# A change to a kernel

A Trainium2 kernel in Tile. Each change is traced through the code before it is run; then its result is given, and at the end why.

## The inputs

From the reference program:

~~~python
D_MODEL = 1024
BATCH = 1
SEQ = 1024
DEPTH = 1
GRID_W = 64
CTX_LEN = 256
HEAD_DIM = 64
A_HEADS = 8
A_KV_HEADS = 2
A_GROUPS = A_HEADS // A_KV_HEADS
B_HEADS = 8
B_KV_HEADS = 2
B_GROUPS = B_HEADS // B_KV_HEADS
WINDOW = 128
BLOCK = 128
ROPE_THETA = 10000.0
D_FF = 2816
CONV_WIDTH = 3
LN_EPS = 1e-5
QK_EPS = 1e-6
N_MOD = 6
DEEPNORM_ALPHA = (2.0 * DEPTH) ** 0.25
DEEPNORM_BETA = (8.0 * DEPTH) ** -0.25
OFF_QA = 0
OFF_KA = OFF_QA + A_HEADS * HEAD_DIM
OFF_VA = OFF_KA + A_KV_HEADS * HEAD_DIM
OFF_QB = OFF_VA + A_KV_HEADS * HEAD_DIM
OFF_KB = OFF_QB + B_HEADS * HEAD_DIM
OFF_VB = OFF_KB + B_KV_HEADS * HEAD_DIM
OFF_GA = OFF_VB + B_KV_HEADS * HEAD_DIM
OFF_GB = OFF_GA + D_MODEL
IN_COLS = OFF_GB + D_MODEL
kernel_name = "hybrid_window_axial_gqa_convffn_dit_layer"
_drawn_inputs = setup_inputs
def setup_inputs(seed: int = 0) -> dict:
    key = jax.random.key(seed)
    ks = jax.random.split(key, 24)
    f32 = jnp.float32
    def normal(k, shape, scale):
        return jax.random.normal(k, shape, f32) * scale
    L = DEPTH
    return {
        "x": normal(ks[0], (BATCH, SEQ, D_MODEL), 1.0),
        "c": normal(ks[1], (BATCH, D_MODEL), 1.0),
        "ctx": normal(ks[2], (BATCH, CTX_LEN, D_MODEL), 1.0),
        "c_ctx": normal(ks[3], (D_MODEL,), 1.0),
        "w_mod": normal(ks[4], (L, D_MODEL, N_MOD * D_MODEL), 0.5 * D_MODEL ** -0.5),
        "b_mod": normal(ks[5], (L, N_MOD * D_MODEL), 0.02),
        "w_in": normal(ks[6], (L, D_MODEL, IN_COLS), D_MODEL ** -0.5),
        "b_in": normal(ks[7], (L, IN_COLS), 0.02),
        "attn_sink": normal(ks[8], (L, A_HEADS), 0.5),
        "q_norm_g": 1.0 + normal(ks[9], (L, HEAD_DIM), 0.05),
        "k_norm_g": 1.0 + normal(ks[10], (L, HEAD_DIM), 0.05),
        "w_branch_a": normal(ks[11], (L, A_HEADS * HEAD_DIM, D_MODEL), (A_HEADS * HEAD_DIM) ** -0.5),
        "w_branch_b": normal(ks[12], (L, B_HEADS * HEAD_DIM, D_MODEL), (B_HEADS * HEAD_DIM) ** -0.5),
        "w_out": normal(ks[13], (L, D_MODEL, D_MODEL), DEEPNORM_BETA * D_MODEL ** -0.5),
        "ln1_g": 1.0 + normal(ks[14], (L, D_MODEL), 0.05),
        "ln1_b": normal(ks[15], (L, D_MODEL), 0.02),
        "w_up": normal(ks[16], (L, D_MODEL, 2 * D_FF), D_MODEL ** -0.5),
        "conv_w": normal(ks[17], (L, CONV_WIDTH, 2 * D_FF), CONV_WIDTH ** -0.5),
        "conv_b": normal(ks[18], (L, 2 * D_FF), 0.02),
        "w_down": normal(ks[19], (L, D_FF, D_MODEL), DEEPNORM_BETA * D_FF ** -0.5),
        "ln2_g": 1.0 + normal(ks[20], (L, D_MODEL), 0.05),
        "ln2_b": normal(ks[21], (L, D_MODEL), 0.02),
    }
def setup_inputs(seed=0):
    import zlib
    import numpy as np
    out = dict(_drawn_inputs(seed))
    spreads = {}
    factors = {'ctx': 8.0,
     'c_ctx': 4.175,
     'b_mod': 6.204,
     'b_in': 8.0,
     'attn_sink': 8.0,
     'q_norm_g': 8.0,
     'k_norm_g': 8.0,
     'w_branch_a': 3.036,
     'ln1_b': 2.857,
     'conv_b': 8.0,
     'ln2_b': 2.756}
    for name, (base, spread) in spreads.items():
        noise = np.random.default_rng([zlib.crc32(name.encode()), seed]).standard_normal(out[name].shape)
        drawn = base * np.exp(spread * noise) if base else spread * noise
        out[name] = jnp.asarray(drawn.astype(out[name].dtype))
    for name, factor in factors.items():
        out[name] = (out[name] * factor).astype(out[name].dtype)
    return out
~~~

## The kernel

This version passes the check below. Parts that the changes do not touch are left out, as marked.

~~~python
from contextlib import ExitStack
import concourse.bass as bass
import concourse.tile as tile
from concourse import mybir
from concourse._compat import with_exitstack
F32 = mybir.dt.float32
R32 = mybir.dt.float32r
AF = mybir.ActivationFunctionType
ALU = mybir.AluOpType
AX = mybir.AxisListType
P = 128
D = 1024
T = 1024
NC = 256
KT = 8
NT = 8
HD = 64
NK = T + NC
FF = 2816
NF = FF // P
GRID = 64
LN_EPS = 1e-5
QK_EPS = 1e-6
ALPHA = 2.0 ** 0.25
HALF = 512
POOL_LO = (), (2, 5, 8)
PLAG = 1
VL = 1
NXT = 17
LAG = 3, 3
FILL_END = 26
XPOS = 2
SPAN = 0.8, 1.0
SPLIT_F = 4
LN1_D = 3500.0, 4500.0, 1500.0, 500.0
LN2_D = 2500.0, 5000.0, 1500.0, 700.0
LN2_S = slice(0, 512), slice(512, 768), slice(768, 1024)
YD = 5000.0, 2200.0
PH = 1, 1
GAP = 1
GLE = "vector", "vector", "vector", "vector"
LN1_S = slice(0, 512), slice(512, 768), slice(768, 1024)
VOFF = 0.0
UHE = "scalar", "scalar"
ULE = "gpsimd", "vector"
WDL = "vector"
GL = "vector"
VSPAN = 1.0
VSC = 0, 1
@with_exitstack
def layer_kernel(
    ctx: ExitStack,
    tc: tile.TileContext,
    xT, ctxT, c_row, cc_row, wmodT, bmod, w_kv, w_qa, w_qb, w_g, b_kv, b_qa, b_qb, b_g,
    sink, qg, kg, w_a, w_b, w_out, ln1, ln2, w_up, conv, convb, w_dn,
    rope_c, rope_s, ident_in, mask_in, out,
):
    nc = tc.nc
    PSUM = bass.MemoryType.PSUM
    def split(src, hi, lo, hi_eng, lo_eng):
        if hi_eng is nc.scalar:
            nc.scalar.copy(hi, src)
        elif hi_eng is nc.gpsimd:
            nc.gpsimd.tensor_scalar(out=hi, in0=src, scalar1=1.0, scalar2=0.0, op0=ALU.mult, op1=ALU.add)
        else:
            hi_eng.tensor_copy(hi, src)
        lo_eng.tensor_tensor(out=lo, in0=src, in1=hi.bitcast(F32), op=ALU.subtract)
    def mm3(ps, a, b, start, stop):
        nc.tensor.matmul(ps, a[0], b[0], start=start, stop=False)
        nc.tensor.matmul(ps, a[0], b[1], start=False, stop=False)
        nc.tensor.matmul(ps, a[1], b[0], start=False, stop=stop)
    const = ctx.enter_context(tc.tile_pool(name="const", bufs=1, side="left"))
    def ctile(shape, dt, name):
        return const.tile(shape, dt, tag=name, name=name)
    ident = ctile([P, P], F32, "ident")
# ... lines 76 to 91 left out
    mhalf = ctile([P, 8], F32, "mhalf")
# ... lines 93 to 95 left out
    hp = tc.alloc_tile_pool(name="hp", bufs=1, side="left", reuse_waits="tile")
    hfree = list(range(19))
    hslot = {}
    def ht(name, shape=(P, T), dt=F32):
        hslot[name] = n = hfree.pop(0)
        return hp.tile(list(shape), dt, tag=f"H{n}", name=name, bufs=1)
    def hput(*names):
        for n in names:
            hfree.append(hslot.pop(n))
    ph1 = tc.alloc_tile_pool(name="ph1", bufs=1, side="right", reuse_waits="tile")
    ps1 = tc.alloc_tile_pool(name="ps1", bufs=8, space=PSUM, reuse_waits="tile")
    def acc_tile(name, dt=F32):
        return ps1.tile([P, 512], dt, tag="acc", name=name)
    ropec = ph1.tile([P, NT, HD], F32, tag="ropec", name="ropec")
    ropes = ph1.tile([P, NT, HD], F32, tag="ropes", name="ropes")
    gcol = ph1.tile([P, 2, HD], F32, tag="gcol", name="gcol")
    def pw(name, shape=(P, 512), dt=F32):
        return ph1.tile(list(shape), dt, tag="pw", name=name, bufs=6)
    def raw(name):
        return ph1.tile([P, 512], F32, tag="raw", name=name, bufs=3)
    def wsplit(wr, nm, le="vector"):
        wh = ph1.tile([P, 512], R32, tag="wp", name=f"wh{nm}", bufs=8)
        wl = ph1.tile([P, 512], R32, tag="wp", name=f"wl{nm}", bufs=8)
        split(wr, wh, wl, nc.scalar, getattr(nc, le))
        return wh, wl
    def bias_tile(src, nm):
        b = ph1.tile([P, 512], F32, tag="bias", name=nm, bufs=2)
        nc.sync.dma_start(b, src.partition_broadcast(P))
        return b
    hTp = tc.alloc_tile_pool(name="hTp", bufs=1, side="right", reuse_waits="tile")
# ... lines 126 to 132 left out
    Q = {}
    acc = [acc_tile(f"q1acc{t}") for t in range(NT)]
    for k in range(KT):
# ... lines 136 to 147 left out
        for j in (0, 1):
            col = j * 8 + k
            junk = ph1.tile([P, D], mybir.dt.bfloat16, tag="junk", name=f"junk{j}_{k}")
# ... lines 151 to 154 left out
        nc.scalar.activation(x, x, AF.Identity, bias=modc[:, k:k + 1], scale=modc[:, 8 + k:9 + k])
        hh = hTp.tile([P, T], R32, tag="hT", name=f"hh{k}", bufs=16)
        hl = hTp.tile([P, T], R32, tag="hT", name=f"hl{k}", bufs=16)
# ... lines 158 to 183 left out
    def bc(ap, H):
        return ap.unsqueeze(1).to_broadcast([P, H, HD])
    def rope(eng, dst, src, H, cs, sn, nm, t1=None, t2=None):
        if t1 is None:
            t1, t2 = pw(f"rt1{nm}"), pw(f"rt2{nm}")
        eng.tensor_tensor(out=t1.rearrange("p (h d) -> p h d", d=HD), in0=src.rearrange("p (h d) -> p h d", d=HD),
                          in1=bc(cs, H), op=ALU.mult)
        sv = src.rearrange("p (h r a f) -> p h r a f", r=2, a=2, f=16)
        tv = t2.rearrange("p (h r a f) -> p h r a f", r=2, a=2, f=16)
        sg = sn.rearrange("p (r a f) -> p r a f", r=2, a=2)
        for a in (0, 1):
            eng.tensor_tensor(out=tv[:, :, :, a, :], in0=sv[:, :, :, 1 - a, :],
                              in1=sg[:, :, a, :].unsqueeze(1).to_broadcast([P, H, 2, 16]), op=ALU.mult)
        eng.tensor_tensor(out=dst, in0=t1, in1=t2, op=ALU.add)
    def gfold(dst, gi, t, eng):
        eng.tensor_tensor(out=dst[:, 0], in0=ropec[:, t], in1=gcol[:, gi], op=ALU.mult)
        sv = ropes[:, t].rearrange("p (r a f) -> p r a f", r=2, a=2)
        gv = gcol[:, gi].rearrange("p (r a f) -> p r a f", r=2, a=2)
        dv = dst[:, 1].rearrange("p (r a f) -> p r a f", r=2, a=2)
        for a in (0, 1):
            eng.tensor_tensor(out=dv[:, :, a, :], in0=sv[:, :, a, :], in1=gv[:, :, 1 - a, :], op=ALU.mult)
    def rms_scale(x3, H, nm, sq):
        nc.scalar.activation(sq.rearrange("p (h d) -> p h d", d=HD), x3, AF.Square)
        ss = ph1.tile([P, 8], F32, tag="ss", name=f"ss{nm}", bufs=4)[:, 0:H]
        nc.vector.tensor_reduce(out=ss, in_=sq.rearrange("p (h d) -> p h d", d=HD), axis=AX.X, op=ALU.add)
        nc.vector.tensor_scalar(out=ss, in0=ss, scalar1=1.0 / HD, scalar2=QK_EPS, op0=ALU.mult, op1=ALU.add)
        nc.gpsimd.tensor_tensor(out=ss, in0=ss, in1=mhalf[:, 0:H], op=ALU.pow)
        return ss
    def rms_apply(x3, H, ss):
        nc.vector.tensor_tensor(out=x3, in0=x3, in1=ss.unsqueeze(2).to_broadcast([P, H, HD]), op=ALU.mult)
    def q_evac(br, t, acc, bias):
        if t % 2 == 0:
            Q[br, t] = ht(f"Q{br}_{t}", (P, 2, 512))
        qq = Q[br, t - t % 2]
        q = qq[:, t % 2]
        if br == 0:
            nc.vector.scalar_tensor_tensor(out=q, in0=acc, scalar=0.125, in1=bias, op0=ALU.mult, op1=ALU.add)
        else:
            nc.vector.tensor_tensor(out=q, in0=acc, in1=bias, op=ALU.add)
    def qtile(br, t):
        return Q[br, t - t % 2][:, t % 2]
    def qpost(br, t):
# ... lines 226 to 228 left out
            def r0():
                rope(nc.gpsimd if t % 3 == 2 else nc.vector, q, q, 8, ropec[:, t], ropes[:, t], f"q0_{t}")
            return [r0]
        st = {}
        def s1():
            st["tb"] = ph1.tile([P, 2, HD], F32, tag="tb", name=f"tbq{t}", bufs=4)
            gfold(st["tb"], 0, t, nc.gpsimd)
            st["ss"] = rms_scale(q3, 8, f"q{t}", pw(f"sqq{t}"))
        def s2():
            rms_apply(q3, 8, st["ss"])
            tb = st["tb"]
            rope(nc.gpsimd if t % 3 == 2 else nc.vector, q, q, 8, tb[:, 0], tb[:, 1], f"q1_{t}")
# ... lines 241 to 245 left out
    KL = [ht(f"KL{h}", dt=R32) for h in range(4)]
    KC = ht("KC", (P, 4, NC), R32)
    VT = [ht(f"VT{t}", (P, 2, 4, P), R32) for t in range(5)]
    bias_kv = bias_tile(b_kv, "bias_kv")
    def kv_post(t, kv):
        st = {}
        kb = kv[:, 128:256].rearrange("p (h d) -> p h d", d=HD)
        def s1():
            vt = VT[t // 2][:, t % 2]
            v3 = kv[:, 256:512].rearrange("p (h d) -> p h d", d=HD)
            nc.scalar.copy(vt[:, :, 0:HD], v3)
            tp = pw(f"ktp{t}")
            st["tp"] = tp = [tp[:, n * P:(n + 1) * P] for n in range(4)]
            st["ss"] = rms_scale(kb, 2, f"k{t}", tp[3])
            if t < NT:
                st["tb"] = ph1.tile([P, 2, HD], F32, tag="tb", name=f"tbk{t}", bufs=4)
                gfold(st["tb"], 1, t, nc.vector)
                rope(nc.vector, kv[:, 0:128], kv[:, 0:128], 2, ropec[:, t], ropes[:, t], f"ka{t}", tp[0], tp[1])
            nc.gpsimd.tensor_tensor(out=vt[:, :, HD:P], in0=v3, in1=vt[:, :, 0:HD].bitcast(F32), op=ALU.subtract)
        def s2():
            rms_apply(kb, 2, st["ss"])
            tp = st["tp"]
            if t < NT:
                tb = st["tb"]
                rope(nc.vector, kv[:, 128:256], kv[:, 128:256], 2, tb[:, 0], tb[:, 1], f"kb{t}", tp[2], tp[3])
            else:
                nc.gpsimd.tensor_tensor(out=kb, in0=kb, in1=bc(gcol[:, 1], 2), op=ALU.mult)
            st["ks"] = ks = pw(f"ks{t}", (P, 4, P), R32)
            k3 = kv[:, 0:256].rearrange("p (h d) -> p h d", d=HD)
            split(k3, ks[:, :, 0:HD], ks[:, :, HD:P], nc.vector, nc.vector)
        def s3():
            ks = st["ks"]
            tr = acc_tile(f"ktr{t}", R32).rearrange("p (h q) -> p h q", h=4)
            for h in range(4):
                nc.tensor.transpose(tr[:, h], ks[:, h], identr)
            if t < NT:
                for h in range(4):
                    nc.scalar.copy(KL[h][:, t * P:(t + 1) * P], tr[:, h])
            else:
                nc.scalar.copy(KC[:, :, (t - NT) * P:(t - NT + 1) * P], tr)
# ... lines 286 to 289 left out
    def prefetch(gi, k):
        nm, src, tiles = groups[gi]
        wr = raw(f"w{nm}{k}")
        nc.sync.dma_start(wr, src[k])
        c = None
        if NT in tiles:
            cx = ph1.tile([P, NC], F32, tag="cx", name=f"cx{k}", bufs=2)
            nc.sync.dma_start(cx, ctxT[k])
            nc.scalar.activation(cx, cx, AF.Identity, bias=modx[:, k:k + 1], scale=modx[:, 8 + k:9 + k])
            c = [ph1.tile([P, NC], R32, tag="ch", name=f"c{a}{k}", bufs=4) for a in "hl"]
            split(cx, *c, nc.vector, nc.vector)
        ready[gi, k] = wsplit(wr, f"{nm}{k}", GLE[gi]), c
# ... lines 302 to 305 left out
    def side_step():
        run = flight + queue[:1]
        del queue[:1]
        flight.clear()
        for t in run:
            t.pop(0)()
            if t:
                flight.append(t)
    order = [(gi, k) for gi in range(4) for k in range(KT)]
    prefetch(0, 0)
    for n, (gi, k) in enumerate(order):
        nm, src, tiles = groups[gi]
# ... lines 318 to 330 left out
        if k == KT - 1:
            for t in tiles:
                if gi < 2:
                    kv = ph1.tile([P, 512], F32, tag="kv", name=f"kv{t}", bufs=6)
                    nc.vector.tensor_tensor(out=kv, in0=acc[t], in1=bias_kv, op=ALU.add)
                    queue.append(kv_post(t, kv))
                else:
                    q_evac(0, t, acc[t], bias_qa)
                    queue.append(qpost(0, t))
        elif n % PH[1] < PH[0]:
            side_step()
    while queue or flight:
        side_step()
    hTp.release()
    ph1.release()
    ps1.release()
    opool = tc.alloc_tile_pool(name="opool", bufs=1, side="right", reuse_waits="tile")
    O = {}
    def otile(br, hf, hl, g):
        key = br, hf, hl, g
        if key not in O:
            O[key] = opool.tile([P, 2, HALF], R32, tag="O", name="O%d%d%d%d" % key, bufs=12)
        return O[key]
    att = tc.alloc_tile_pool(name="att", bufs=1, side="right", reuse_waits="tile")
    ps2 = tc.alloc_tile_pool(name="ps2", bufs=1, space=PSUM, reuse_waits="tile")
    dpool = ctx.enter_context(tc.tile_pool(name="dpool", bufs=1, space=bass.MemoryType.DRAM))
    maskr = att.tile([P, 2, P], R32, tag="mask", name="maskr")
    mtmp = att.tile([P, 2, P], F32, tag="ot", name="mtmp")
    nc.sync.dma_start(mtmp.rearrange("p a b -> p (a b)"), mask_in)
    nc.vector.tensor_copy(maskr, mtmp)
    def pt_tile(name, dt=F32):
        return ps2.tile([P, 512], dt, tag="pt", name=name, bufs=3)
    def s_tile(name):
        return ps2.tile([P, T], F32, tag="s", name=name, bufs=2)
    def p_tile(name):
        return att.tile([P, T], F32, tag="p", name=name, bufs=8)
    def small(name, shape):
        return att.tile(list(shape), F32, tag=name.split("_")[0], name=name,
                        bufs=4)
    class Unit:
        def __init__(self, br, i, g):
            self.br, self.i, self.g = br, i, g
            self.id = f"{br}_{i}_{g}"
            if br == 1:
                self.k0, self.w, self.nc_ = 0, T, 2
                self.kt = list(range(10))
            else:
                w = [j for j in (i - 1, i, i + 1) if 0 <= j < NT]
                self.k0, self.w, self.nc_ = w[0] * P, len(w) * P, 1
                self.kt = w + [8, 9]
            self.pc = {}
        def qprep(self):
            nm = self.id
            q3 = qtile(self.br, self.i)[:, self.g * 256:(self.g + 1) * 256].rearrange("p (h d) -> p h d", d=HD)
            qs = att.tile([P, 4, P], R32, tag="qs", name=f"qs{nm}", bufs=1)
# ... lines 386 to 389 left out
            q1 = att.tile([P, 512], R32, tag="q1", name=f"q1{nm}", bufs=2)
            q2 = att.tile([P, 512], R32, tag="q2", name=f"q2{nm}", bufs=2)
# ... lines 392 to 394 left out
            self.q = q1, q2
        def qk(self, o, h, ks, stop=True):
            hs = slice(h * P, (h + 1) * P)
            nc.tensor.matmul(o, self.q[0][:, hs], ks, start=True, stop=False)
            nc.tensor.matmul(o, self.q[1][:, hs], ks, start=False, stop=stop)
        def begin(self):
            self.nm = small(f"nm_{self.id}", (P, 4))
            self.nml = small(f"nml_{self.id}", (P, 4))
            self.sm = small(f"sm_{self.id}", (P, 4))
            self.other = negsink[:, self.g * 4:self.g * 4 + 4]
        def soft(self, s, p, h, nm, sm):
            nc.scalar.activation(p, s, AF.Exp, bias=nm[:, h:h + 1], accum_out=sm[:, h:h + 1])
# ... lines 407 to 432 left out
        def cxp(self):
            kh = self.br * 2 + self.g
            s = s_tile(f"s{self.id}_x")
            for h in range(4):
                self.qk(s[:, h * NC:(h + 1) * NC], h, KC[:, kh])
            self.other = small(f"nmc_{self.id}", (P, 4))
            self.smc = small(f"smc_{self.id}", (P, 4))
            nc.vector.reduce_max(self.other, s.rearrange("p (a b) -> p a b", a=4), axis=AX.X, negate=True)
            p = p_tile(f"p{self.id}_x")
            for h in range(4):
                self.pc[h, 1] = p[:, h * NC:(h + 1) * NC]
                self.soft(s[:, h * NC:(h + 1) * NC], self.pc[h, 1], h, self.other, self.smc)
        def norm(self):
# ... lines 446 to 460 left out
            dn = dpool.tile([4, P], F32, tag="dn", name=f"dn{self.id}", bufs=4)
            nc.sync.dma_start(dn.rearrange("h q -> q h"), self.sm)
            self.rb = att.tile([P, 2, P], F32, tag="rb", name=f"rb{self.id}", bufs=2)
# ... lines 464 to 466 left out
        def score_steps(self):
            steps = [lambda h=h: self.lat(h) for h in range(4)]
            if self.br:
                steps.insert(0, self.cxp)
            return [self.begin] + steps + [self.norm]
        def pslice(self, h, n):
            if self.br and n >= NT:
                return self.pc[h, 1][:, (n - NT) * P:(n - NT + 1) * P]
            return self.pc[h, 0][:, n * P:(n + 1) * P]
        def value_steps(self):
# ... lines 477 to 479 left out
            def tr_step(n):
# ... lines 481 to 483 left out
                hi = att.tile([P, 512], R32, tag="pth", name=f"pth{nm}_{n}", bufs=4)
                lo = att.tile([P, 512], R32, tag="ptl", name=f"ptl{nm}_{n}", bufs=4)
                pooled = n in POOL_LO[self.br]
                if pooled:
                    rw = att.tile([P, 512], F32, tag="ptr", name=f"prw{nm}_{n}", bufs=2)
# ... lines 489 to 495 left out
            def av_step(n):
                first = self.left == len(kt)
                self.left -= 1
                if first:
                    self.av = ps2.tile([P, 512], F32, tag="av", name=f"av{nm}")
                hi, lo = parts.pop(n)
                v = VT[kt[n] // 2][:, kt[n] % 2, vh]
                nc.tensor.matmul(self.av, v, hi, start=first, stop=False)
                nc.tensor.matmul(self.av, v, lo, start=False, stop=self.left == 0)
            def out_step():
                av = self.av
                up = att.tile([HD, 512], F32, tag="up", name=f"up{nm}", bufs=1)
                nc.scalar.copy(up, av[HD:P])
                ot = att.tile([P, 2, P], F32, tag="ot", name=f"ot{nm}", bufs=1)
                for h in range(2):
                    nc.vector.tensor_tensor(out=ot[h * HD:(h + 1) * HD],
                                            in0=av[0:HD].rearrange("p (a b q) -> p a b q", b=2, q=P)[:, :, h],
                                            in1=up.rearrange("p (a b q) -> p a b q", b=2, q=P)[:, :, h], op=ALU.add)
                nc.gpsimd.tensor_tensor(out=ot, in0=ot, in1=self.rb, op=ALU.mult)
                hf = self.i // 4
                qs = slice((self.i % 4) * P, (self.i % 4 + 1) * P)
                split(ot, otile(self.br, hf, 0, self.g)[:, :, qs], otile(self.br, hf, 1, self.g)[:, :, qs],
                      nc.gpsimd, nc.gpsimd)
            def step(n):
                pooled = tr_step(n)
                clk[0] += 1
                avq.append((self, n, clk[0] + LAG[self.br] + (PLAG if pooled else 0)))
                av_issue()
# ... lines 524 to 527 left out
    clk = [0]
    def av_issue(flush=False):
        while avq:
            u = avq[0][0]
            c = [e for e in avq if e[0] is u and (flush or e[2] <= clk[0])]
            if not c:
                return
            e = min(c, key=lambda e: e[2])
            avq.remove(e)
            u.av_step(e[1])
            if u.left == 0:
                u.out_step()
    bT = {}
    def branch_steps(br, wsrc, halves, wpool, engs):
        steps = []
        w = {}
        def ld(f2, key):
            r = wpool.tile([P, 8, P], F32, tag="wraw", name=f"rwb{br}_{key}", bufs=1)
            nc.sync.dma_start(r, wsrc[f2])
            h = wpool.tile([P, 8, P], R32, tag="whl", name=f"hwb{br}_{key}", bufs=2)
            l = wpool.tile([P, 8, P], R32, tag="whl", name=f"lwb{br}_{key}", bufs=2)
            split(r, h, l, *engs)
            w[f2] = h, l
        def grp(f, hf, mk):
            if (br, f) not in bT:
                bT[br, f] = ht(f"bT{br}_{f}")
            wh, wl = w[f // 2]
            ps = mk(f"b{br}_{f}_{hf}")
            for j in range(4):
                k = (f % 2) * 4 + j
                a = O[br, hf, 0, j // 2][:, j % 2], O[br, hf, 1, j // 2][:, j % 2]
                mm3(ps, (wh[:, k], wl[:, k]), a, j == 0, j == 3)
            nc.scalar.copy(bT[br, f][:, hf * HALF:(hf + 1) * HALF], ps)
        for f2 in range(4):
            steps.append(lambda f2=f2: ld(f2, f"{f2}_{halves[0]}"))
            for f in (2 * f2, 2 * f2 + 1):
                for hf in halves:
                    steps.append(lambda f=f, hf=hf: grp(f, hf, pt_tile))
        return steps
    def done(br, i, g):
        if g and i % 2:
            hput(f"Q{br}_{i - 1}")
        if g and i == NT - 1:
            hput(f"KL{br * 2}", f"KL{br * 2 + 1}")
# ... lines 572 to 577 left out
    for u in range(nu + 1):
        vs = []
        while vq and (vq[0] <= u - VL or vq[0] >= 16 or u >= 17):
            vs += units[vq.pop(0)].value_steps()
        ss = []
        if u < nu:
            ss = units[u].score_steps()
            if u + 2 < nu:
                ss.append(units[u + 2].qprep)
        if u == 18:
            fill += branch_steps(0, w_a, (0, 1), att, (nc.gpsimd, nc.gpsimd))
        nf = 0
        if u >= 18:
            nf = -(-len(fill) // (FILL_END - u)) if u < FILL_END else len(fill)
        fs = [fill.pop(0) for _ in range(nf)]
        tot = max(len(vs), len(ss), 1)
        seq = []
        for lst, of, sp in ((ss, 0.0, SPAN[u >= 17]), (vs, VOFF, VSPAN), (fs, 0.0, 1.0)):
            for n, st_ in enumerate(lst):
                seq.append((of + sp * (n + 0.5) / len(lst), st_))
        for _, st_ in sorted(seq, key=lambda e: e[0]):
            st_()
        if u < nu:
            vq.append(u)
            done(units[u].br, units[u].i, units[u].g)
    av_issue(True)
    hput("KC", *[f"VT{t}" for t in range(5)])
    for st_ in branch_steps(1, w_b, (0, 1), att, (nc.scalar, nc.vector)):
        st_()
    ps2.release()
    att.release()
    post = tc.alloc_tile_pool(name="post", bufs=1, side="left", reuse_waits="tile")
    ps3 = tc.alloc_tile_pool(name="ps3", bufs=1, space=PSUM, reuse_waits="tile")
    opool.release()
    za = tc.alloc_tile_pool(name="za", bufs=1, side="right", reuse_waits="tile")
    def ta(name, dt=F32):
        return za.tile([P, T], dt, tag="A", name=name, bufs=8)
    def tz(name, dt=F32):
        return za.tile([P, T], dt, tag="Z", name=name, bufs=8)
    def tm(name, dt=F32, w=T):
        return post.tile([P, w], dt, tag="m", name=name, bufs=4)
    def big(name):
        return ps3.tile([P, T], F32, tag="big", name=name, bufs=3)
    def sml(name, w=512):
        return ps3.tile([P, w], F32, tag="sml", name=name, bufs=2)
    def weight(src, nm, n, tag="w", he=None, le=None, bufs=4, rtag="raw", rbufs=2):
        r = post.tile([P, n, P], F32, tag=rtag, name=f"r{nm}", bufs=rbufs)
        nc.sync.dma_start(r, src)
        h = post.tile([P, n, P], R32, tag=tag, name=f"h{nm}", bufs=bufs)
        l = post.tile([P, n, P], R32, tag=tag, name=f"l{nm}", bufs=bufs)
        split(r, h, l, he or nc.gpsimd, le or nc.gpsimd)
        return h, l
    def hsl(hf):
        return slice(hf * HALF, (hf + 1) * HALF)
    def gemm(ps, w, a, n, halves=(0, 1), hook=None):
        for k in range(n):
            for hf in halves:
                s = hsl(hf)
                mm3(ps[:, s], (w[0][:, k], w[1][:, k]), (a[k][0][:, s], a[k][1][:, s]), k == 0, k == n - 1)
                if hook:
                    hook()
    hg = []
    for k in range(KT):
        x = tm(f"xg{k}")
        nc.sync.dma_start(x, xT[k])
        nc.scalar.activation(x, x, AF.Identity, bias=modc[:, k:k + 1], scale=modc[:, 8 + k:9 + k])
        mk = tz if k < 4 else ta
        h, l = mk(f"gh{k}", R32), mk(f"gl{k}", R32)
        split(x, h, l, nc.vector, nc.vector)
        hg.append((h, l))
    csb = tm("csb")
    nc.sync.dma_start(csb, c_row.partition_broadcast(P))
    nc.scalar.activation(csb, csb, AF.Silu)
    late = list(range(16, 48))
    def mods(n):
        for _ in range(min(n, len(late))):
            col = late.pop(0)
            w = tm(f"wml{col}")
            nc.sync.dma_start(w, wmodT[col])
            nc.vector.tensor_tensor_reduce(out=w, in0=w, in1=csb, scale=1.0, scalar=bmc[:, col:col + 1],
                                           op0=ALU.mult, op1=ALU.add, accum_out=modc[:, col:col + 1])
    mrg = []
    for f in range(KT):
        gw = [(weight(w_g[br * 8 + f], f"wg{br}_{f}", 8), big(f"g{br}_{f}")) for br in (0, 1)]
        if f == 0:
            for k in range(KT):
                for w, ps in gw:
                    for hf in (0, 1):
                        mm3(ps[:, hsl(hf)], (w[0][:, k], w[1][:, k]), (hg[k][0][:, hsl(hf)], hg[k][1][:, hsl(hf)]),
                            k == 0, k == KT - 1)
        for br, (w, ps) in enumerate(gw):
            if f:
                gemm(ps, w, hg, 8)
            sg = tm(f"sg{br}_{f}")
            nc.scalar.activation(sg, ps, AF.Sigmoid, bias=bgc[:, br * 8 + f:br * 8 + f + 1])
            nc.vector.tensor_tensor(out=bT[br, f], in0=bT[br, f], in1=sg, op=ALU.mult)
        m = bT[0, f]
        nc.vector.tensor_tensor(out=m, in0=m, in1=bT[1, f], op=ALU.add)
        mh, ml = ht(f"mh{f}", dt=R32), ht(f"ml{f}", dt=R32)
        split(m, mh, ml, nc.vector, nc.vector)
        hput(f"bT0_{f}", f"bT1_{f}")
# ... lines 679 to 685 left out
    def tiny(name):
        return post.tile([P, 8], F32, tag="tiny", name=name, bufs=6)
    def bcast_row(cols, n, nm):
        dg = tm(f"dg{nm}", w=HALF).rearrange("p (a b) -> p a b", b=P)
        nc.vector.tensor_tensor(out=dg[:, 0:n], in0=ident.unsqueeze(1).to_broadcast([P, n, P]),
                                in1=cols.unsqueeze(2).to_broadcast([P, n, P]), op=ALU.mult)
        ps = sml(f"bc{nm}")
        nc.tensor.matmul(ps[:, 0:n * P], onesf, dg[:, 0:n].rearrange("p a b -> p (a b)"), start=True, stop=True)
        return ps[:, 0:n * P]
    sqs = []
    def ln_flush():
        while sqs:
            sqs.pop(0)()
    def ln_add(zf, zs, zq, s, first, nm, qe, se):
        w = s.stop - s.start
        ln_flush()
        if first:
            nc.scalar.activation(zq[:, s], zf[:, s], AF.Square)
            nc.gpsimd.tensor_scalar(out=zs[:, s], in0=zf[:, s], scalar1=1.0, scalar2=0.0, op0=ALU.mult, op1=ALU.add)
            return
        q = tm(f"sq{nm}", w=w)
        nc.scalar.activation(q, zf[:, s], AF.Square)
        se.tensor_tensor(out=zs[:, s], in0=zs[:, s], in1=zf[:, s], op=ALU.add)
        sqs.append(lambda: qe.tensor_tensor(out=zq[:, s], in0=zq[:, s], in1=q, op=ALU.add))
    pend = []
    clock = [0.0]
    def tick(n):
        clock[0] += n
        while pend and clock[0] >= pend[0][0]:
            d, fn = pend.pop(0)
            clock[0] -= d
            fn()
        if not pend:
            clock[0] = 0.0
    def drain(keep=0):
        while len(pend) > keep:
            pend.pop(0)[1]()
            clock[0] = 0.0
    def ln_steps(z, zs, zq, s, nm, emit, first, gap, gap2, each):
        w = s.stop - s.start
        n = w // P
        mv, m2, rs, mr = (tiny(f"{a}{nm}") for a in ("mv", "m2", "rs", "mr"))
        bcs = []
        def stats():
            ln_flush()
            st = sml(f"st{nm}")
            for t in range(n):
                ts = slice(s.start + t * P, s.start + (t + 1) * P)
                nc.tensor.matmul(st[:, t:t + 1], zs[:, ts], onec, start=True, stop=True)
                nc.tensor.matmul(st[:, n + t:n + t + 1], zq[:, ts], onec, start=True, stop=True)
            nc.vector.tensor_scalar(out=mv[:, 0:2 * n], in0=st[:, 0:2 * n], scalar1=1.0 / D, scalar2=None,
                                    op0=ALU.mult)
            nc.vector.tensor_tensor(out=m2[:, 0:n], in0=mv[:, 0:n], in1=mv[:, 0:n], op=ALU.mult)
            nc.vector.scalar_tensor_tensor(out=rs[:, 0:n], in0=mv[:, n:2 * n], scalar=LN_EPS, in1=m2[:, 0:n],
                                           op0=ALU.add, op1=ALU.subtract)
            nc.gpsimd.tensor_tensor(out=rs[:, 0:n], in0=rs[:, 0:n], in1=mhalf[:, 0:n], op=ALU.pow)
            nc.vector.tensor_tensor(out=mr[:, 0:n], in0=mv[:, 0:n], in1=rs[:, 0:n], op=ALU.mult)
        def cast():
            for a, c in (("r", rs), ("m", mr)):
                o = post.tile([P, HALF], F32, tag="mrs", name=f"{a}b{nm}", bufs=2)[:, 0:w]
                nc.scalar.copy(o, bcast_row(c[:, 0:n], n, f"{a}{nm}"))
                bcs.append(o)
        def apply(f):
            zf = z[f][:, s]
            nc.vector.tensor_tensor(out=zf, in0=zf, in1=bcs[0], op=ALU.mult)
            e = nc.gpsimd if f % 2 else nc.vector
            e.tensor_tensor(out=zf, in0=zf, in1=bcs[1], op=ALU.subtract)
            emit(f, s)
        return [(first, stats), (gap, cast)] + [(gap2 if f == 0 else each, lambda f=f: apply(f)) for f in range(KT)]
    z = [None] * KT
    zs, zq = tm("zs1"), tm("zq1")
    full = slice(0, T)
    wts = {}
    def wout_start(f):
        wts[f] = weight(w_out[f], f"wo{f}", 8, tag="w" if f < SPLIT_F + 2 else "wd", he=nc.scalar, le=nc.vector)
        z[f] = tz(f"z{f}")
        nc.sync.dma_start(z[f], xT[f])
        nc.gpsimd.tensor_scalar(out=z[f], in0=z[f], scalar1=ALPHA, scalar2=0.0, op0=ALU.mult, op1=ALU.add)
    def wout_z(f, s, ps):
        nc.vector.scalar_tensor_tensor(out=z[f][:, s], in0=ps, scalar=modc[:, 16 + f:17 + f], in1=z[f][:, s],
                                       op0=ALU.mult, op1=ALU.add)
        ln_add(z[f], zs, zq, s, f == 0, f"a{f}_{s.start}", nc.vector if f >= SPLIT_F else nc.gpsimd, nc.gpsimd)
    for f in range(SPLIT_F):
        wout_start(f)
        ps = big(f"y{f}")
# ... lines 771 to 775 left out
    def emit1(f, s):
        w = s.stop - s.start
        if s.start == 0:
            h2n.append((ht(f"h2h{f}", dt=R32), ht(f"h2l{f}", dt=R32)))
        t = tm(f"h2t{f}_{s.start}", w=w)
        nc.scalar.activation(t, z[f][:, s], AF.Identity, bias=lnx[:, 8 + f:9 + f], scale=lnx[:, f:f + 1])
        split(t, h2n[f][0][:, s], h2n[f][1][:, s], nc.vector, nc.vector if f % 2 else nc.gpsimd)
    def mm_ticked(o, w, a, s, n=KT):
        for k in range(n):
            mm3(o, (w[0][:, k], w[1][:, k]), (a[k][0][:, s], a[k][1][:, s]), k == 0, k == n - 1)
            tick((s.stop - s.start) / 0.8)
    hput(*[f"m{a}{f}" for f in range(KT) for a in "hl"])
    for si, s in enumerate(LN1_S):
# ... lines 789 to 797 left out
    def up_start(j, gv, tag="w"):
        if (j, gv) not in ups:
            w = weight(w_up[2 * j + gv], f"wu{gv}_{j}", 8, tag=tag, he=getattr(nc, UHE[gv]), le=getattr(nc, ULE[gv]))
            ups[j, gv] = big(f"u{gv}_{j}"), w, set()
        return ups[j, gv]
    def up_mm(j, gv, slices):
        ps, w, done = up_start(j, gv)
        for s in slices:
            if s.start not in done:
                mm_ticked(ps[:, s], w, h2n, s)
                done.add(s.start)
    def zscale(f):
        if f % 2:
            nc.gpsimd.tensor_scalar(out=z[f], in0=z[f], scalar1=lnx[:, 16 + f:17 + f],
                                    scalar2=lnx[:, 24 + f:25 + f], op0=ALU.mult, op1=ALU.add)
        else:
            nc.scalar.activation(z[f], z[f], AF.Identity, bias=lnx[:, 24 + f:25 + f], scale=lnx[:, 16 + f:17 + f])
# ... lines 815 to 832 left out
    def wd_load(j, tag):
        wdn[j] = weight(w_dn[j], f"wd{j}", 8, tag=tag, he=nc.scalar, le=getattr(nc, WDL), rtag="rawd", rbufs=1)
    def y_mm(ps, f, js, s, start, stop):
        for n, j in enumerate(js):
            mm3(ps, (wdn[j][0][:, f], wdn[j][1][:, f]), (gts[j][0][:, s], gts[j][1][:, s]), start and n == 0,
                stop and n == len(js) - 1)
    def accum(f, s, ps):
        nc.vector.scalar_tensor_tensor(out=z[f][:, s], in0=ps, scalar=modc[:, 40 + f:41 + f], in1=z[f][:, s],
                                       op0=ALU.mult, op1=ALU.add)
    def chunk(f, hf, js):
        ps = sml(f"y{js[0]}_{f}_{hf}")
        y_mm(ps, f, js, hsl(hf), True, True)
        accum(f, hsl(hf), ps)
    for j, gv in ((0, 0), (0, 1), (1, 0)):
        up_start(j, gv, "wd" if j else "w")
    for si, s in enumerate(LN1_S):
# ... lines 849 to 867 left out
    zs2, zq2 = tm("zs2"), tm("zq2")
    def emit2(f, s):
        w = s.stop - s.start
        t = ht(f"of{f}_{s.start}", (P, w))
        hput(f"of{f}_{s.start}")
        nc.scalar.activation(t, z[f][:, s], AF.Identity, bias=ln2c[:, 8 + f:9 + f], scale=ln2c[:, f:f + 1])
        nc.sync.dma_start(out[f][:, s], t)
    js = list(range(NF - 4, NF))
    hput(*[f"h2{a}{f}" for f in range(KT) for a in "hl"])
    ps3.release()
    ps4 = tc.alloc_tile_pool(name="ps4", bufs=1, space=PSUM, reuse_waits="tile")
    def sml(name, w=512):
        return ps4.tile([P, w], F32, tag="sml", name=name, bufs=8)
    for si, s in enumerate(LN2_S):
        w = s.stop - s.start
        for f in range(KT):
            o = sml(f"yl{f}_{s.start}")[:, 0:w]
            y_mm(o, f, js, s, True, True)
            accum(f, s, o)
            ln_add(z[f], zs2, zq2, s, f == 0, f"b{f}_{s.start}", nc.vector, nc.gpsimd)
            tick(len(js) * w / 0.8)
        pend += ln_steps(z, zs2, zq2, s, f"b{si}", emit2, *LN2_D)
    drain()
    ps4.release()
    za.release()
    post.release()
    hp.release()
def _arrange(i):
    import numpy as np
    def A(a):
        return np.ascontiguousarray(a)
    x = np.asarray(i["x"])[0]
    ctx = np.asarray(i["ctx"])[0]
    w_mod = np.asarray(i["w_mod"])[0]
    w_in = np.asarray(i["w_in"])[0]
    b_in = np.asarray(i["b_in"])[0]
    w_up = np.asarray(i["w_up"])[0]
    w_dn = np.asarray(i["w_down"])[0]
# ... lines 906 to 908 left out
    def col(v):
        return np.asarray(v).reshape(-1, P).T
    def tiles(w):
        k, n = w.shape
        return w.reshape(k // P, P, n // P, P).transpose(2, 1, 0, 3)
    def pair(w):
        t = tiles(w)
        return t.reshape(4, 2, P, 4, P).transpose(0, 2, 1, 3, 4).reshape(4, P, 8, P)
# ... lines 917 to 928 left out
    big = np.float32(-(2.0 ** 100))
    mask = np.concatenate([np.where(ki >= qi, np.float32(0), big), np.where(ki <= qi, np.float32(0), big)], 1)
    a = dict(
# ... lines 932 to 940 left out
        w_g=A(tiles(w_in[:, 1536:])),
# ... lines 942 to 945 left out
        sink=A(np.asarray(i["attn_sink"])[0]),
        qg=A(np.asarray(i["q_norm_g"])[0]),
        kg=A(np.asarray(i["k_norm_g"])[0]),
        w_a=A(pair(np.asarray(i["w_branch_a"])[0])),
        w_b=A(pair(np.asarray(i["w_branch_b"])[0])),
        w_out=A(tiles(np.asarray(i["w_out"])[0])),
        ln1=A(np.concatenate([col(np.asarray(i["ln1_g"])[0]), col(np.asarray(i["ln1_b"])[0])], 1)),
        ln2=A(np.concatenate([col(np.asarray(i["ln2_g"])[0]), col(np.asarray(i["ln2_b"])[0])], 1)),
        w_up=A(up),
        conv=A(cw.reshape(3, 2 * NF, P).transpose(2, 1, 0)),
        convb=A(col(np.asarray(i["conv_b"])[0])),
        w_dn=A(dn),
        rope_c=A(cs.reshape(NT, P, HD).transpose(1, 0, 2)),
        rope_s=A(sn.reshape(NT, P, HD).transpose(1, 0, 2)),
        ident_in=np.eye(P, dtype=np.float32),
        mask_in=A(mask),
    )
    return a
def kernel(**inputs):
    import numpy as _np
    import concourse.bacc as _bacc
    import concourse.tile as _tile
    from concourse import mybir as _mybir
    from concourse.bass_utils import run_bass_kernel_spmd as _run
    nc = _bacc.Bacc("TRN2", target_bir_lowering=False, num_devices=1)
    arrays, args = {}, {}
    for name, a in _arrange(inputs).items():
        arrays[f"in_{name}_dram"] = a
        args[name] = nc.dram_tensor(f"in_{name}_dram", a.shape, _mybir.dt.from_np(a.dtype), kind="ExternalInput").ap()
    out = nc.dram_tensor("out_0_dram", (KT, P, T), _mybir.dt.float32, kind="ExternalOutput").ap()
    with _tile.TileContext(nc) as tc:
        layer_kernel(tc, out=out, **args)
    r = _run(nc, [arrays], core_ids=[0])
    got = _np.asarray(r.results[0]["out_0_dram"])
    return _np.ascontiguousarray(got.reshape(D, T).T).reshape(1, T, D)
~~~

## The check

Each version is built for the chip and then run in the instruction-level simulator with its race detector on. The run must end, and the outputs must be finite and agree with the reference within bounds. A version can fail by a data race, a semaphore race, a deadlock, NaN or inf, wrong values, a read of memory that it has not written, or a refusal by the build. The simulator fills memory that was never written with NaN and refuses most reads of bytes that still belong to an earlier tile. Tile gives a tile its slot at its first write; tiles of one tag take their slots in the order in which the code first writes them, while other ready work may be reordered; a deadlock over slots is found when the kernel is built. The race detector takes semaphore waits and drains, with what follows from them, as order. Queue order serves between TensorE's matmuls and transposes, except in the row-tile case below; on another engine it does not order a compute instruction's write after an earlier compute instruction's read, whatever the distance. It also counts as data races, when nothing orders them, two engines on one PSUM bank and 32-partition quadrant, reads included; two matmuls from different row tiles of one tiling mode into one bank and quadrant; and two Pool instructions in which different Q7 cores both read or both write the same 16 partitions, the cores being counted from each operand's start partition. A wait on an engine's compute instruction covers its earlier compute instructions. Most reads of SBUF or PSUM bytes last written under another tensor's name are refused, padding included.

## Change 1, to the kernel above

~~~diff
--- before.py
+++ after.py
@@ -32,11 +32,19 @@
 XPOS = 2
 SPAN = 0.8, 1.0
 SPLIT_F = 4
-LN1_D = 3500.0, 4500.0, 1500.0, 500.0
-LN2_D = 2500.0, 5000.0, 1500.0, 700.0
+LN1_D = 3500.0, 3000.0, 1000.0, 700.0
+LN2_D = 2500.0, 4000.0, 1500.0, 700.0
 LN2_S = slice(0, 512), slice(512, 768), slice(768, 1024)
 YD = 5000.0, 2200.0
 PH = 1, 1
+YE = 6
+OTP = (0, 0), (1, 0)
+OTO = (0, 0), (0, 1), (1, 0), (1, 1)
+OTK = 4
+OTA = 1
+OTB = 2
+PSO = 6, 7, 4, 5, 0, 1, 2, 3
+LN2_P = 1, 2, 2
 GAP = 1
 GLE = "vector", "vector", "vector", "vector"
 LN1_S = slice(0, 512), slice(512, 768), slice(768, 1024)
@@ -52,7 +60,7 @@
     ctx: ExitStack,
     tc: tile.TileContext,
     xT, ctxT, c_row, cc_row, wmodT, bmod, w_kv, w_qa, w_qb, w_g, b_kv, b_qa, b_qb, b_g,
-    sink, qg, kg, w_a, w_b, w_out, ln1, ln2, w_up, conv, convb, w_dn,
+    sink, qg, kg, w_a, w_b, w_out, ln1, ln2, ln2_row, w_up, conv, convb, w_dn,
     rope_c, rope_s, ident_in, mask_in, out,
 ):
     nc = tc.nc
@@ -344,7 +352,7 @@
     hTp.release()
     ph1.release()
     ps1.release()
-    opool = tc.alloc_tile_pool(name="opool", bufs=1, side="right", reuse_waits="tile")
+    opool = tc.alloc_tile_pool(name="opool", bufs=1, side="left", reuse_waits="tile")
     O = {}
     def otile(br, hf, hl, g):
         key = br, hf, hl, g
@@ -538,7 +546,7 @@
             if u.left == 0:
                 u.out_step()
     bT = {}
-    def branch_steps(br, wsrc, halves, wpool, engs):
+    def branch_steps(br, wsrc, halves, wpool, engs, f2s=range(4)):
         steps = []
         w = {}
         def ld(f2, key):
@@ -558,7 +566,7 @@
                 a = O[br, hf, 0, j // 2][:, j % 2], O[br, hf, 1, j // 2][:, j % 2]
                 mm3(ps, (wh[:, k], wl[:, k]), a, j == 0, j == 3)
             nc.scalar.copy(bT[br, f][:, hf * HALF:(hf + 1) * HALF], ps)
-        for f2 in range(4):
+        for f2 in f2s:
             steps.append(lambda f2=f2: ld(f2, f"{f2}_{halves[0]}"))
             for f in (2 * f2, 2 * f2 + 1):
                 for hf in halves:
@@ -584,6 +592,9 @@
             ss = units[u].score_steps()
             if u + 2 < nu:
                 ss.append(units[u + 2].qprep)
+        if u == 31:
+            first = branch_steps(1, w_b, (0, 1), att, (nc.gpsimd, nc.gpsimd), (0,))
+            first[0]()
         if u == 18:
             fill += branch_steps(0, w_a, (0, 1), att, (nc.gpsimd, nc.gpsimd))
         nf = 0
@@ -602,14 +613,13 @@
             done(units[u].br, units[u].i, units[u].g)
     av_issue(True)
     hput("KC", *[f"VT{t}" for t in range(5)])
-    for st_ in branch_steps(1, w_b, (0, 1), att, (nc.scalar, nc.vector)):
+    for st_ in first[1:]:
         st_()
     ps2.release()
     att.release()
-    post = tc.alloc_tile_pool(name="post", bufs=1, side="left", reuse_waits="tile")
+    za = tc.alloc_tile_pool(name="za", bufs=1, side="right", reuse_waits="tile")
+    wq = tc.alloc_tile_pool(name="wq", bufs=1, side="right", reuse_waits="tile")
     ps3 = tc.alloc_tile_pool(name="ps3", bufs=1, space=PSUM, reuse_waits="tile")
-    opool.release()
-    za = tc.alloc_tile_pool(name="za", bufs=1, side="right", reuse_waits="tile")
     def ta(name, dt=F32):
         return za.tile([P, T], dt, tag="A", name=name, bufs=8)
     def tz(name, dt=F32):
@@ -621,30 +631,53 @@
     def sml(name, w=512):
         return ps3.tile([P, w], F32, tag="sml", name=name, bufs=2)
     def weight(src, nm, n, tag="w", he=None, le=None, bufs=4, rtag="raw", rbufs=2):
-        r = post.tile([P, n, P], F32, tag=rtag, name=f"r{nm}", bufs=rbufs)
+        if rtag:
+            r = post.tile([P, n, P], F32, tag=rtag, name=f"r{nm}", bufs=rbufs)
+        else:
+            r = ht(f"r{nm}", (P, n, P))
+            hput(f"r{nm}")
         nc.sync.dma_start(r, src)
-        h = post.tile([P, n, P], R32, tag=tag, name=f"h{nm}", bufs=bufs)
-        l = post.tile([P, n, P], R32, tag=tag, name=f"l{nm}", bufs=bufs)
+        pool = wq if tag == "w" else post
+        h = pool.tile([P, n, P], R32, tag=tag, name=f"h{nm}", bufs=bufs)
+        l = pool.tile([P, n, P], R32, tag=tag, name=f"l{nm}", bufs=bufs)
         split(r, h, l, he or nc.gpsimd, le or nc.gpsimd)
         return h, l
     def hsl(hf):
         return slice(hf * HALF, (hf + 1) * HALF)
-    def gemm(ps, w, a, n, halves=(0, 1), hook=None):
+    def gemm(ps, w, a, n, halves=(0, 1)):
         for k in range(n):
             for hf in halves:
                 s = hsl(hf)
                 mm3(ps[:, s], (w[0][:, k], w[1][:, k]), (a[k][0][:, s], a[k][1][:, s]), k == 0, k == n - 1)
-                if hook:
-                    hook()
     hg = []
-    for k in range(KT):
-        x = tm(f"xg{k}")
+    def hgate(k):
+        x = ht(f"xg{k}")
+        hput(f"xg{k}")
         nc.sync.dma_start(x, xT[k])
         nc.scalar.activation(x, x, AF.Identity, bias=modc[:, k:k + 1], scale=modc[:, 8 + k:9 + k])
         mk = tz if k < 4 else ta
         h, l = mk(f"gh{k}", R32), mk(f"gl{k}", R32)
         split(x, h, l, nc.vector, nc.vector)
         hg.append((h, l))
+    wb = {f2: weight(w_b[f2], f"wb{f2}", 8, he=nc.scalar, le=nc.vector, rtag=None) for f2 in (1, 2)}
+    for f in range(2, KT):
+        bT[1, f] = ht(f"bT1_{f}")
+        w = wb[f // 2]
+        ps = big(f"b1_{f}")
+        for j in range(4):
+            k = (f % 2) * 4 + j
+            for hf in (0, 1):
+                a = O[1, hf, 0, j // 2][:, j % 2], O[1, hf, 1, j // 2][:, j % 2]
+                mm3(ps[:, hsl(hf)], (w[0][:, k], w[1][:, k]), a, j == 0, j == 3)
+        nc.scalar.copy(bT[1, f], ps)
+        for k in range(len(hg), min(len(hg) + 2, KT)):
+            hgate(k)
+        if f == 3:
+            wb[3] = weight(w_b[3], "wb3", 8, he=nc.scalar, le=nc.vector, rtag=None)
+        if f == 5:
+            gw0 = weight(w_g[0], "wg0_0", 8, he=nc.scalar, le=nc.vector, rtag=None)
+    opool.release()
+    post = tc.alloc_tile_pool(name="post", bufs=1, side="left", reuse_waits="tile")
     csb = tm("csb")
     nc.sync.dma_start(csb, c_row.partition_broadcast(P))
     nc.scalar.activation(csb, csb, AF.Silu)
@@ -658,16 +691,10 @@
                                            op0=ALU.mult, op1=ALU.add, accum_out=modc[:, col:col + 1])
     mrg = []
     for f in range(KT):
-        gw = [(weight(w_g[br * 8 + f], f"wg{br}_{f}", 8), big(f"g{br}_{f}")) for br in (0, 1)]
-        if f == 0:
-            for k in range(KT):
-                for w, ps in gw:
-                    for hf in (0, 1):
-                        mm3(ps[:, hsl(hf)], (w[0][:, k], w[1][:, k]), (hg[k][0][:, hsl(hf)], hg[k][1][:, hsl(hf)]),
-                            k == 0, k == KT - 1)
-        for br, (w, ps) in enumerate(gw):
-            if f:
-                gemm(ps, w, hg, 8)
+        for br in (0, 1):
+            w = gw0 if f + br == 0 else weight(w_g[br * 8 + f], f"wg{br}_{f}", 8)
+            ps = big(f"g{br}_{f}")
+            gemm(ps, w, hg, 8)
             sg = tm(f"sg{br}_{f}")
             nc.scalar.activation(sg, ps, AF.Sigmoid, bias=bgc[:, br * 8 + f:br * 8 + f + 1])
             nc.vector.tensor_tensor(out=bT[br, f], in0=bT[br, f], in1=sg, op=ALU.mult)
@@ -721,7 +748,7 @@
         while len(pend) > keep:
             pend.pop(0)[1]()
             clock[0] = 0.0
-    def ln_steps(z, zs, zq, s, nm, emit, first, gap, gap2, each):
+    def ln_steps(z, zs, zq, s, nm, emit, first, gap, gap2, each, pm=2):
         w = s.stop - s.start
         n = w // P
         mv, m2, rs, mr = (tiny(f"{a}{nm}") for a in ("mv", "m2", "rs", "mr"))
@@ -748,7 +775,7 @@
         def apply(f):
             zf = z[f][:, s]
             nc.vector.tensor_tensor(out=zf, in0=zf, in1=bcs[0], op=ALU.mult)
-            e = nc.gpsimd if f % 2 else nc.vector
+            e = nc.vector if (f + 1) % pm else nc.gpsimd
             e.tensor_tensor(out=zf, in0=zf, in1=bcs[1], op=ALU.subtract)
             emit(f, s)
         return [(first, stats), (gap, cast)] + [(gap2 if f == 0 else each, lambda f=f: apply(f)) for f in range(KT)]
@@ -874,21 +901,86 @@
         nc.sync.dma_start(out[f][:, s], t)
     js = list(range(NF - 4, NF))
     hput(*[f"h2{a}{f}" for f in range(KT) for a in "hl"])
+    lnr = ht("lnr", (P, 2, HALF)), ht("lnr2", (P, 2, HALF))
+    for a in (0, 1):
+        nc.sync.dma_start(lnr[a], ln2_row[a].partition_broadcast(P))
     ps3.release()
     ps4 = tc.alloc_tile_pool(name="ps4", bufs=1, space=PSUM, reuse_waits="tile")
-    def sml(name, w=512):
-        return ps4.tile([P, w], F32, tag="sml", name=name, bufs=8)
-    for si, s in enumerate(LN2_S):
+    ring = list(PSO)
+    def sml(name, w=512, keep=False):
+        n = ring.pop(0)
+        if not keep:
+            ring.append(n)
+        return ps4.tile([P, w], F32, tag=f"r{n}", name=name)
+    for n in range(8):
+        ps4.tile([P, 512], F32, tag=f"r{n}", name=f"r{n}")
+    def y_first(f):
+        o = sml(f"yl{f}_0")[:, LN2_S[0]]
+        y_mm(o, f, js[:-1], LN2_S[0], True, False)
+        return o
+    early = {f: y_first(f) for f in range(YE)}
+    for si, s in enumerate(LN2_S[:-1]):
         w = s.stop - s.start
         for f in range(KT):
-            o = sml(f"yl{f}_{s.start}")[:, 0:w]
-            y_mm(o, f, js, s, True, True)
+            if si == 0 and f in early:
+                o = early[f]
+                y_mm(o, f, js[-1:], s, False, True)
+            else:
+                o = sml(f"yl{f}_{s.start}")[:, 0:w]
+                y_mm(o, f, js, s, True, True)
             accum(f, s, o)
             ln_add(z[f], zs2, zq2, s, f == 0, f"b{f}_{s.start}", nc.vector, nc.gpsimd)
             tick(len(js) * w / 0.8)
-        pend += ln_steps(z, zs2, zq2, s, f"b{si}", emit2, *LN2_D)
+        pend += ln_steps(z, zs2, zq2, s, f"b{si}", emit2, *LN2_D, LN2_P[si])
+    s = LN2_S[-1]
+    w = s.stop - s.start
+    nt = w // P
+    zt = []
+    bst = post.tile([P, nt, 2, 6], F32, tag="bst", name="bst")
+    mv = post.tile([P, nt, 2], F32, tag="bmv", name="bmv")
+    nm = post.tile([P, nt], F32, tag="bnm", name="bnm")
+    def tok(f):
+        if f % 4 == 0:
+            zt.append([sml(f"zt{f}_{t}", keep=True) for t in range(nt)])
+        for t in range(nt):
+            nc.tensor.transpose(zt[-1][t][:, (f % 4) * P:(f % 4 + 1) * P],
+                                z[f][:, s.start + t * P:s.start + (t + 1) * P], ident)
+            if f % 4 == 3:
+                nc.vector.bn_stats(out=bst[:, t, f // 4], in_=zt[-1][t])
+    for f in range(KT):
+        o = sml(f"yl{f}_{s.start}")[:, 0:w]
+        y_mm(o, f, js, s, True, True)
+        accum(f, s, o)
+        tick(len(js) * w / 0.8)
+        if f:
+            tok(f - 1)
+    tok(KT - 1)
+    for t in range(nt):
+        nc.vector.bn_aggr(out=mv[:, t], in_=bst[:, t].rearrange("p a b -> p (a b)"))
+    nc.vector.tensor_scalar(out=mv[:, :, 1], in0=mv[:, :, 1], scalar1=LN_EPS, scalar2=None, op0=ALU.add)
+    nc.gpsimd.tensor_tensor(out=mv[:, :, 1], in0=mv[:, :, 1], in1=mhalf[:, 0:nt], op=ALU.pow)
+    nc.vector.scalar_tensor_tensor(out=nm, in0=mv[:, :, 0], scalar=-1.0, in1=mv[:, :, 1], op0=ALU.mult, op1=ALU.mult)
+    ot = {}
+    def last(t, a):
+        o = ot[t, a]
+        nc.vector.tensor_tensor(out=o, in0=o, in1=lnr[0][:, a], op=ALU.mult)
+        e = nc.gpsimd if (t, a) in OTP else nc.vector
+        e.tensor_tensor(out=o, in0=o, in1=lnr[1][:, a], op=ALU.add)
+        ts = slice(s.start + t * P, s.start + (t + 1) * P)
+        nc.sync.dma_start(out[4 * a:4 * a + 4, :, ts].rearrange("f p q -> p f q"),
+                          o.rearrange("p (f q) -> p f q", q=P))
+    drain(OTK)
+    for n in OTO:
+        t, a = n
+        o = ot[n] = ht(f"ot{t}_{a}", (P, HALF))
+        nc.scalar.activation(o, zt[a][t], AF.Identity, bias=nm[:, t:t + 1], scale=mv[:, t, 1:2])
+        drain(max(len(pend) - OTA, 0))
+    for t, a in OTO:
+        last(t, a)
+        drain(max(len(pend) - OTB, 0))
     drain()
     ps4.release()
+    wq.release()
     za.release()
     post.release()
     hp.release()
@@ -951,6 +1043,7 @@
         w_out=A(tiles(np.asarray(i["w_out"])[0])),
         ln1=A(np.concatenate([col(np.asarray(i["ln1_g"])[0]), col(np.asarray(i["ln1_b"])[0])], 1)),
         ln2=A(np.concatenate([col(np.asarray(i["ln2_g"])[0]), col(np.asarray(i["ln2_b"])[0])], 1)),
+        ln2_row=A(np.stack([np.asarray(i["ln2_g"])[0], np.asarray(i["ln2_b"])[0]])).reshape(2, 2, HALF),
         w_up=A(up),
         conv=A(cw.reshape(3, 2 * NF, P).transpose(2, 1, 0)),
         convb=A(col(np.asarray(i["conv_b"])[0])),
@@ -961,8 +1054,15 @@
         mask_in=A(mask),
     )
     return a
+def _assemble(got):
+    import numpy as np
+    got = np.asarray(got)
+    s = LN2_S[-1].start
+    r = np.empty((T, KT, P), got.dtype)
+    r[:s] = got[:, :, :s].transpose(2, 0, 1)
+    r[s:] = got[:, :, s:].reshape(KT, P, -1, P).transpose(2, 1, 0, 3).reshape(T - s, KT, P)
+    return r.reshape(1, T, D)
 def kernel(**inputs):
-    import numpy as _np
     import concourse.bacc as _bacc
     import concourse.tile as _tile
     from concourse import mybir as _mybir
@@ -976,5 +1076,4 @@
     with _tile.TileContext(nc) as tc:
         layer_kernel(tc, out=out, **args)
     r = _run(nc, [arrays], core_ids=[0])
-    got = _np.asarray(r.results[0]["out_0_dram"])
-    return _np.ascontiguousarray(got.reshape(D, T).T).reshape(1, T, D)
+    return _assemble(r.results[0]["out_0_dram"])
~~~

### Trace

1. Hunks in order.
   - Constants: LN1_D and LN2_D retimed. YE, OTP, OTO, OTK, OTA, OTB, PSO and LN2_P are new.
   - Signature: `ln2_row` added. `opool` moves to the left side.
   - `branch_steps` gains `f2s`; at `u == 31` it makes `first` and runs its load. Only f2=0 stays in `att`/`ps2`.
   - `za` and the new `wq` sit on the right; `post` comes after `opool.release()`.
   - `weight` may stage through an H slot, and tag "w" lives in `wq`. `hgate` stages x in H slots.
   - Branch-b groups f=2..7 run in `big`. Gate loop simplified with `gw0`. `ln_steps` gains `pm`.
   - Tail: `lnr`, PSUM tags r0..r7, early y groups, token-major last slice with `bn_stats`, transposed output DMA, `_assemble`.

2. Pool stack order. Left: const, hp, opool; `opool.release()` then `post`, then `post.release()` and `hp.release()`. Right: att is released, then za, wq; the end has `wq.release()` before `za.release()`. Nesting holds on both sides.

3. Does the overlap of opool, za and wq fit? hp is 19×4096 = 77824; O is 12×4096 = 49152; A and Z are 65536; "w" is 4×4096 = 16384. Sum 208896 plus const. Const lines are partly unprinted, so a bound is needed from the first phase, which builds: ropec/ropes/gcol 4608, pw 12288, raw 6144, wp 16384, bias 4096, junk 2048, ss 128, tb 2048, cx 2048, ch 4096, kv 12288 = 66176; hTp 65536; hp 77824. That is 209536 plus the same const. The new peak is 640 bytes smaller.

4. Late phase: post shows raw 8192, wd 16384, rawd 4096, m 16384, tiny 192, mrs 4096; wq 16384; za 65536; hp 77824; sum 209088. The new bst is 96 bytes, and bmv and bnm are padded to 32 each: 209248, still below 209536. Tags in left-out lines are unknown, but growth is only 160 bytes.

5. Is `first` bound and its load safe? The loads use `wraw` (1) and `whl` (2), last used by the w_a fill. `FILL_END - u` empties fill by u=25, so all its readers precede u=31 in code. `first[1:]` makes bT1_0 and bT1_1 after KC and VT are put back. Closed.

6. "w" slots: wb1 and wb2 take four. wb3 is written after f=2,3 read wb1; `gw0` after f=4,5 read wb2; the next gate weight follows the f=6,7 reads of wb3. Each waiting tile depends only on earlier code, so there is no cycle. `gw0` loads w_g[0], which is index br*8+f for f+br=0.

7. H slots: 8 bT0 tiles are held, then bT1 grows to 8, leaving 3. `hgate` does `ht` then `hput` at once; could another tile take the slot before x is read? The put goes to the list's end and no `ht` call comes before the split finishes; a later tile on that tag waits for x's readers. The mh/ml pair needs 2 of 3 free. hgate trips: f=2 makes k 0,1; f=3 makes 2,3; f=5 makes 6,7, so `hg` has 8, with gh/gl filling Z with 8 and A with 8.

8. Is `post` used before it exists? Up to `opool.release()` the calls use `rtag=None`, tag "w", `ht`, `tz`, `ta` and `big`; none touches post. `tm("csb")` follows it. O readers in f=2..7 precede the release.

9. PSUM ring. Could an early accumulation share a tag with another tile? `y_first` for f 0..5 takes 6,7,4,5,0,1; ring becomes 2,3,6,7,4,5,0,1. Each runs three js with `stop=False`, start on the first only; the rest goes in with `start=False`. f=6 and f=7 take r2 and r3, so no early bank is restarted before its accum. A pending callback taking `sml` there would break it: up matmuls read all of h2n, so the LN1 stats and casts have been consumed by then, though lines 849 to 867 are partly unseen. The eight placeholder tiles are never written, and so take no slot.

10. Slice 1: ticks are 4·256/0.8 = 1280. Stats fires at f=1, cast at f=5 (7680−2500 exceeds 4000), applies start at f=6. Each `sml` is consumed in the same function. In the last slice `keep=True` removes two tags at tok(0), two at tok(4), leaving four rotating. No kept tag is handed out again.

11. Token tiles: four fp32 transposes into one bank, each at its own 128 columns. The Trainium skill says that a starting matmul clears bits, not data, over the zero region, so earlier columns survive. `bn_stats` reads all 512 only at f%4==3. z[f] in columns 768..1023 is final after `accum(f, s, o)`, and applies touch only earlier slices.

12. Statistics: bst is [P,2,2,6], aggregated from 12 to mean and variance over 1024. eps is added, pow −0.5 runs on Pool over SBUF, nm = −mean·rstd. The activation gives zt·rstd+nm from PSUM on ScalarE. Scalar and Vector both read the zt banks: the activation depends on mv, which follows the `bn_stats`. Legal and ordered.

13. `lnr` is written by DMA before any use; `ln2_row` (2,2,512) gives gain and bias with halves a, matching zt[a]. At least 16 H slots are free after the h2 tiles are put, enough for 2 lnr, 4 ot and the `of` tiles.

14. `_assemble` reshapes to [f,p,t,q] and transposes (2,1,0,3), giving token t·128+p. First part: transpose(2,0,1). Both are right, and `emit2` never writes columns from 768.

15. Pending steps: `sqs` left from slice 1 is popped by `ln_flush` in its stats. mrs (2) is rewritten only after apply 7 of slice 0 by pend order; tiny (6) reuses mv and m2 of slice 0 after their reads. `pm=1` sends every subtract to Pool on SBUF. Final `drain()` empties pend. Shadowed `nm`, `s`, `w` and `ot` are parameters or locals in the closures that use those names.

16. Weighing: no fault follows from the printed lines. The riskiest access is the early accumulation across reused PSUM tags, closed by `ring.append(n)` with f=6,7 taking r2 and r3. Remaining doubt is in space margins and unseen lines. The forecast is a pass.

Verdict before the run: it passes the check (chance of passing: 84 in 100).

### Result

The version passed the check.

## Why change 1 passed

A near version deadlocked:

~~~text
DeadlockException: Deadlock detected!
Tile zt4_1_14265 (needed by I-14267, InstMatmult from kernel.py::937) is waiting for a slot of tag 'r3' of pool 'ps4' (bufs=1); all of that tag's slots are held by zt0_0_14175.
Tile yl6_768_14268 (needed by I-14269, InstMatmult from kernel.py::72) is waiting for a slot of tag 'r4' of pool 'ps4' (bufs=1); all of that tag's slots are held by zt0_1_14176.
If the tiles on a line above must be live at the same time, raise bufs= for their tag or give some of them another tag.
  line 1058, in kernel: with _tile.TileContext(nc) as tc:
~~~

From that version to this one (the hunks that bear on the fault; one other is left out):

~~~diff
--- before.py
+++ after.py
@@ -903,9 +908,13 @@
     ps4 = tc.alloc_tile_pool(name="ps4", bufs=1, space=PSUM, reuse_waits="tile")
     ring = list(PSO)
-    def sml(name, w=512):
-        ring.append(ring.pop(0))
-        return ps4.tile([P, w], F32, tag=f"r{ring[-1]}", name=name)
+    def sml(name, w=512, keep=False):
+        n = ring.pop(0)
+        if not keep:
+            ring.append(n)
+        return ps4.tile([P, w], F32, tag=f"r{n}", name=name)
+    for n in range(8):
+        ps4.tile([P, 512], F32, tag=f"r{n}", name=f"r{n}")
     def y_first(f):
-        o = sml(f"yl{f}_0")
+        o = sml(f"yl{f}_0")[:, LN2_S[0]]
         y_mm(o, f, js[:-1], LN2_S[0], True, False)
         return o
@@ -933,5 +942,5 @@
     def tok(f):
         if f % 4 == 0:
-            zt.append([sml(f"zt{f}_{t}") for t in range(nt)])
+            zt.append([sml(f"zt{f}_{t}", keep=True) for t in range(nt)])
         for t in range(nt):
             nc.tensor.transpose(zt[-1][t][:, (f % 4) * P:(f % 4 + 1) * P],
@@ -952,14 +961,23 @@
     nc.gpsimd.tensor_tensor(out=mv[:, :, 1], in0=mv[:, :, 1], in1=mhalf[:, 0:nt], op=ALU.pow)
     nc.vector.scalar_tensor_tensor(out=nm, in0=mv[:, :, 0], scalar=-1.0, in1=mv[:, :, 1], op0=ALU.mult, op1=ALU.mult)
+    ot = {}
+    def last(t, a):
+        o = ot[t, a]
+        nc.vector.tensor_tensor(out=o, in0=o, in1=lnr[0][:, a], op=ALU.mult)
+        e = nc.gpsimd if (t, a) in OTP else nc.vector
+        e.tensor_tensor(out=o, in0=o, in1=lnr[1][:, a], op=ALU.add)
+        ts = slice(s.start + t * P, s.start + (t + 1) * P)
+        nc.sync.dma_start(out[4 * a:4 * a + 4, :, ts].rearrange("f p q -> p f q"),
+                          o.rearrange("p (f q) -> p f q", q=P))
+    drain(OTK)
+    for n in OTO:
+        t, a = n
+        o = ot[n] = ht(f"ot{t}_{a}", (P, HALF))
+        nc.scalar.activation(o, zt[a][t], AF.Identity, bias=nm[:, t:t + 1], scale=mv[:, t, 1:2])
+        drain(max(len(pend) - OTA, 0))
+    for t, a in OTO:
+        last(t, a)
+        drain(max(len(pend) - OTB, 0))
     drain()
-    for t in range(nt):
-        for a in (0, 1):
-            o = ht(f"ot{t}_{a}", (P, HALF))
-            nc.scalar.activation(o, zt[a][t], AF.Identity, bias=nm[:, t:t + 1], scale=mv[:, t, 1:2])
-            nc.vector.tensor_tensor(out=o, in0=o, in1=lnr[0][:, a], op=ALU.mult)
-            e = nc.gpsimd if a else nc.vector
-            e.tensor_tensor(out=o, in0=o, in1=lnr[1][:, a], op=ALU.add)
-            ts = slice(s.start + t * P, s.start + (t + 1) * P)
-            nc.sync.dma_start(out[4 * a:4 * a + 4, :, ts].rearrange("f p q -> p f q"), o.rearrange("p (f q) -> p f q", q=P))
     ps4.release()
     wq.release()
~~~

The place that could most easily break is the last slice's token tiles. `zt[0]` is written from `tok(0)` on, and its last reader is `nc.scalar.activation(o, zt[a][t], ...)`. That reader needs `nm` and `mv`, which need `bn_stats` of the second pair `zt[1]`. All four banks must therefore be live together while `yl` tiles and pending callbacks keep drawing from the same ring.

The near version's `ring.append(ring.pop(0))` put every tag back. From `zt0_0` the calls run zt0_0, zt0_1, yl2, yl3, yl4, one callback tile (likely `st` from `stats`), yl5, zt4_0, zt4_1. The ninth returns to the first tag and the tenth, yl6, to the second. The message says exactly this: `zt4_1` waits for r3 held by `zt0_0`, `yl6_768` for r4 held by `zt0_1`. Freeing r3 needs the activation, which needs the transposes into zt4_1, hence a cycle.

Here `if not keep: ring.append(n)` with `keep=True` in `tok` retires each token tag, so the later `yl` and callback tiles rotate over the remaining tags, six and then four, whose tiles are read within their own step. The deciding rule, that a tile waits for its tag's slot until the holder is done, comes from the message.

On a chip. No chip run of this version is shown, and a pass in the simulator leaves that open.

The trace in hindsight. The forecast was right. Step 10 decided it: "No kept tag is handed out again" holds, with two tags removed at `tok(0)` and two at `tok(4)`, four left. Step 12 supplies the other half, since the activation depends on `mv`; the steps never join them into the cycle that rotation would make. Step 16 ranks the early accumulation as riskiest, whereas the near run broke on the token tiles.

Two sentences of the trace are too wide. Step 9 says that a pending callback taking `sml` would break the early sums; a single draw would take `r2`, then f=6 `r3` and f=7 `r6`, whose early tile `accum` has read by then. Step 15 calls `s` and `ot` parameters or locals in the closures that use them; `tok` and `last` read `s`, and `last` reads `ot`, from the enclosing function, where they hold the values meant. The sums 209536, 208896, 209088 and 209248, the ring order in step 9 and the clock in step 10 recount correctly.

Steps 3, 4 and 9 rested partly on left-out lines. The pass settles that space sufficed, that the unwritten placeholder tiles did no harm, and that no late callback disturbed the early sums in the simulator.

To carry over. When tiles drawn from a rotating ring of single-slot tags must outlive several later draws, count the draws, pending callbacks included, up to the last reader. Check that this reader does not depend on a tile that would take the same tag.
